# A change to a kernel

A Trainium2 kernel in raw Bass. Each change is traced through the code before it is run; then its result is given, and at the end why.

## The inputs

From the reference program:

~~~python
D_MODEL = 1024
BATCH = 1
SEQ = 256
DEPTH = 2
DEC_BATCH = 8
DEC_SEQ = 8
PAST_LEN = 1024
PAGE_SIZE = 128
HEAD_DIM = 64
N_MIX_HEADS = D_MODEL // HEAD_DIM
A_HEADS = 6
B_HEADS = 5
C_HEADS = N_MIX_HEADS - A_HEADS - B_HEADS
C_DK = 64
C_DV = HEAD_DIM
D_MIX = (A_HEADS + B_HEADS) * HEAD_DIM + C_HEADS * C_DV
D_FF = 2816
MOBA_BLOCK = 256
MOBA_TOPK = 3
MOBA_Q_BLOCK = 16
FOX_Q_BLOCK = 128
HGRN_CHUNK = 64
ROPE_THETA = 10000.0
FOX_BIAS_INIT = 2.0
EPS = 1e-6
NEG_BIG = -1e30
IN_SPLIT_SIZES = (A_HEADS * HEAD_DIM,) * 3 + (B_HEADS * HEAD_DIM,) * 3 + (B_HEADS,) + (C_HEADS * C_DK, C_HEADS * C_DK, C_HEADS * C_DV, C_HEADS * C_DV)
D_IN = sum(IN_SPLIT_SIZES)
kernel_name = 'hymba_moba_fox_hgrn2_macaron_step'
~~~

The reference program's inputs, by name, type and shape:

~~~text
x_prompt: float32 [1, 256, 1024]
x_sample: float32 [8, 8, 1024]
cache_moba_k: float32 [2, 80, 128, 6, 64]
cache_moba_v: float32 [2, 80, 128, 6, 64]
cache_fox_k: float32 [2, 80, 128, 5, 64]
cache_fox_v: float32 [2, 80, 128, 5, 64]
cache_fox_logf: float32 [2, 80, 128, 5]
state_hgrn: float32 [2, 8, 5, 64, 64]
page_table: int32 [8, 8]
norm_ffn1_g: float32 [2, 1024]
ffn1_w_gate: float32 [2, 1024, 2816]
ffn1_w_up: float32 [2, 1024, 2816]
ffn1_w_down: float32 [2, 2816, 1024]
norm_mix_g: float32 [2, 1024]
w_in: float32 [2, 1024, 3397]
fox_f_bias: float32 [2, 5]
hgrn_lb_logits: float32 [2, 320]
hgrn_norm_g: float32 [2, 64]
w_out: float32 [2, 1024, 1024]
norm_ffn2_g: float32 [2, 1024]
ffn2_w_gate: float32 [2, 1024, 2816]
ffn2_w_up: float32 [2, 1024, 2816]
ffn2_w_down: float32 [2, 2816, 1024]
norm_final_g: float32 [1024]
~~~

## The kernel

This version passes the check below. Parts that the changes do not touch are left out, as marked.

~~~python
import itertools
from contextlib import ExitStack
import numpy as np
import concourse.bass as bass
from concourse import mybir
F32 = mybir.dt.float32
F32R = mybir.dt.float32r
I32 = mybir.dt.int32
U32 = mybir.dt.uint32
ALU = mybir.AluOpType
ACT = mybir.ActivationFunctionType
AX = mybir.AxisListType
ds = bass.ds
D, SEQ, DEPTH, DB, DS = 1024, 256, 2, 8, 8
# ... lines 15 to 17 left out
NS = DB * DS
NT = SEQ + NS
KT_D = D // 128
FT = FF // 128
# ... lines 22 to 29 left out
ROWS = 112
LEVELS = 7
_THIRD = [0, 128, 192]
_col = {}
_c = 0
for _n, _w in (("qa", AW), ("ka", AW), ("va", AW), ("qf", BW), ("kf", BW), ("vf", BW), ("ff", BH),
               ("qc", BW), ("fc", BW), ("ic", BW), ("gc", BW)):
# ... lines 37 to 51 stand in the diff
              ("fox_k_prompt", "fox_k_sample", BW), ("fox_v_prompt", "fox_v_sample", BW))
KEY_OUTS, VALUE_OUTS = (0, 2), (1, 3)
ROW_GROUPS = ("ka", "kf", "va", "vf", "ic")
ROPED = [T["qa"] + j for j in range(3)] + [T["ka"] + j for j in range(3)]
HEADS = [(h // 2, h % 2) for h in range(AH + BH)]
HEADS5 = [(0, 0), (0, 1), (1, 0), (1, 1), (2, 1)]
ORD = [0, 2, 1, 3, 4]
HCOL = [0, 64, 128, 192, 320]
GU, DOWN, WIN, WOUT = FT // 2, 6, WIN_CHUNKS // 2, 4
OFF = {"ffn1": 0, "down1": GU, "win": GU + DOWN, "wout": GU + DOWN + WIN,
       "ffn2": GU + DOWN + WIN + WOUT, "down2": 2 * GU + DOWN + WIN + WOUT}
USES = 2 * GU + 2 * DOWN + WIN + WOUT
C, _w0 = {}, 0
for _n, _w in (("ident", 128), ("ones", 128), ("blk", 128), ("perm", 128), ("cos", NT), ("sin", NT),
# ... lines 66 to 68 left out
    C[_n] = (_w0, _w)
    _w0 += _w
NC_COLS = _w0
def constants():
# ... lines 73 to 115 left out
    for e, (g, at) in enumerate(((0, 0), (0, 8), (1, 0), (1, 8), (0, 16))):
        bsel[64 + e, g, at:at + DS] = 1.0
# ... lines 118 to 128 left out
    for L in range(DEPTH):
# ... lines 130 to 152 left out
UNIT = {name: n for n, name in enumerate(ring_units())}
# ... lines 154 to 156 left out
def ring_reads():
    reads, previous, done, last = {}, {}, {}, {}
    for name in ring_units():
        bank, act = ring_bank(*name), read_by_act(name)
        done[bank, act] = done.get((bank, act), 0) + 1
        reads[name] = done[bank, act]
# ... lines 163 to 166 left out
class Chain:
    def __init__(self, eng, sem):
        self.eng, self.sem, self.base, self.n = eng, sem, 0, 0
    def mark(self, ins):
        self.n += 1
        return ins.then_inc(self.sem, 1)
    def catch_up(self):
        self.eng.wait_ge(self.sem, self.base + self.n)
    def link(self, ins):
        self.mark(ins)
# ... lines 177 to 183 left out
def trunk(nc, a, outs):
    ctx = ExitStack()
    with ctx:
        def sb(name, shape, dt=F32, into=ctx):
            return into.enter_context(nc.sbuf_tensor(name, shape, dt))
        def sem(name):
            return ctx.enter_context(nc.semaphore(name))
# ... lines 191 to 205 left out
        rstd = sb("rstd", [128, NT])
# ... lines 207 to 210 left out
        raw = [sb(f"raw{s}", [128, 8, 256]) for s in range(2)]
# ... lines 212 to 215 left out
        with ExitStack() as r0:
            whi.append(sb("whi1", [128, 8, 256], F32R, r0))
            wlo.append(sb("wlo1", [128, 8, 256], F32R, r0))
# ... lines 219 to 227 left out
        P = sb("P", [128, 32 * NT + 64])
        pt = lambda n: P[:, n * NT:(n + 1) * NT]
# ... lines 230 to 257 left out
        mixed = P[:, T["va"] * NT:(T["va"] + 8) * NT].rearrange("p (j t) -> p j t", j=8)
# ... lines 259 to 268 left out
        spread_values = [x[0:NS, 0:512] for x in (b[0], P[:, T["qc"] * NT:], P[:, T["fc"] * NT:], b[3], b[2])]
        a_blocks = idle[:, 2352:2352 + CH * 256].rearrange("p (h t) -> p h t", h=CH)
        a_cross = idle[:, 0:CH * 128].rearrange("p (h t) -> p h t", h=CH)
        PS = ctx.enter_context(nc.psum_tensor("PS", [128, 8, 512], F32))
# ... lines 273 to 283 left out
        vector_step, scalar_step = sem("vector_step"), sem("scalar_step")
        raw_in = [sem(f"raw_in{s}") for s in range(2)]
        hi_done = [sem(f"hi_done{s}") for s in range(2)]
        split_done = [sem(f"split_done{s}") for s in range(2)]
        w_free = [sem(f"weights_free{s}") for s in range(2)]
        gate_ready, gate_scaled, silu_done, up_ready, up_used, h_done = (
            sem(n) for n in ("gate_ready", "gate_scaled", "silu_done", "up_ready", "up_used", "h_done"))
        acc_ready, acc_used = sem("acc_ready"), sem("acc_used")
# ... lines 292 to 297 stand in the diff
        rows_turned, rows_copied_dve, rows_copied_act = sem("rows_turned"), sem("rows_copied_dve"), sem("rows_copied_act")
        prompt_scores_ready, prompt_probs_ready, prompt_probs_turned, prompt_probs_copied, prompt_out_ready, prompt_out_copied, prompt_max_ready, prompt_exp_ready, prompt_scores_read = (
            sem(n) for n in ("prompt_scores_ready", "prompt_probs_ready", "prompt_probs_turned", "prompt_probs_copied", "prompt_out_ready", "prompt_out_copied",
                             "prompt_max_ready", "prompt_exp_ready", "prompt_scores_read"))
        rec_own_sums_done = sem("rec_own_sums_done")
        rec_sigmoids_ready, rec_qk_ready, rec_logf_ready = (sem(n) for n in ("rec_sigmoids_ready", "rec_qk_ready", "rec_logf_ready"))
        decay_logs_ready, decays_ready, level_factors_ready, level_products_ready, level_products_taken, cross_products_copied = (sem(n) for n in ("decay_logs_ready", "decays_ready", "level_factors_ready", "level_products_ready", "level_products_taken", "cross_products_copied"))
# ... lines 305 to 335 left out
        def tile_done(eng, j, first_ready, n, s, use):
            if j == 0:
                eng.wait_ge(first_ready, n + 1)
            else:
                eng.wait_ge(w_free[s], use + 2)
# ... lines 341 to 343 left out
        def _(sp):
            def fill(s, use, parts):
                sp.wait_ge(split_done[s], use + 1)
                for n, (dst, src) in enumerate(parts):
                    ins = sp.dma_start(dst, src)
                    ins.then_inc(raw_in[s], 16 if len(parts) == 2 else 32)
            def gu_chunk(f, L, i):
                u = L * USES + OFF[f"ffn{f + 1}"] + i
                for s, w in ((0, wg[f]), (1, wu[f])):
                    fill(s, u, [(raw[s][:, :, :], gu_v(w)[:, ds(L * 8, 8), ds(i * 256, 256)])])
            def down_chunks(f, L):
                wdv = wd[f].rearrange("l (k p) n -> p (l k) n", p=128)
                with sp.Fori(0, 2) as m:
                    for n in range(6):
                        dp, kk = divmod(n, 3)
                        nk = 8 if kk < 2 else FT - 16
                        fill(n % 2, L * USES + OFF[f"down{f + 1}"] + m * 3 + n // 2,
                             [(raw[n % 2][:, 0:nk, :], wdv[:, ds(L * FT + kk * 8, nk), ds(m * 512 + dp * 256, 256)])])
            def wout_chunks(L, m):
                u = L * USES + OFF["wout"] + m
                rows = lambda r0, n: a["w_out"][ds(L, 1), r0:r0 + n, ds(m * 256, 256)]
                fill(0, u, [(raw[0][:, 0:5, :], rows(0, 640).rearrange("l (k p) n -> p (l k) n", p=128))])
                sp.wait_ge(split_done[1], u + 1)
                sp.dma_start(raw[1][0:64, 0, :], rows(640, 64).rearrange("l p n -> (l p) n")).then_inc(wout_in, 16)
                fill(1, u, [(raw[1][64:128, 0, :], rows(960, 64).rearrange("l p n -> (l p) n")),
                            (raw[1][:, 1:3, :], rows(704, 256).rearrange("l (k p) n -> p (l k) n", p=128))])
# ... lines 370 to 375 left out
            sp.dma_start(pages[:, :], a["page_table"].rearrange("(o b) n -> o (b n)", o=1)).then_inc(page_table_in, 16)
            sp.dma_start(K[:, 128:], a["consts"][:, 128:]).then_inc(tables_in, 16)
            sp.wait_ge(page_table_in, 16)
            for L in range(DEPTH):
                with sp.Fori(1, GU) as i:
                    gu_chunk(0, L, i)
                down_chunks(0, L)
# ... lines 383 to 391 stand in the diff
                    Q, s = L * DB + q, pg % 4
                    if q == 0 and pg < 4:
                        for w in range(2):
                            sp.wait_ge(split_done[w], L * USES + OFF["wout"] + 1)
                    else:
                        block, a_ = divmod(Q * NPG + pg - 4, 2)
                        sp.wait_ge(keys_turned, 3 * block + 2 + a_)
                    page = sp.value_load(pages[0:1, q * NPG + pg:q * NPG + pg + 1], min_val=0, max_val=NPOOL - 1)
                    sp.dma_start(key_pages[:, s, 0:AW], kmv[:, ds(page + L * NPOOL, 1), :].rearrange("p a c -> p (a c)")).then_inc(k_in[s], 16)
                    sp.dma_start(key_pages[:, s, AW:AW + BW], kfv[:, ds(page + L * NPOOL, 1), :].rearrange("p a c -> p (a c)")).then_inc(k_in[s], 16)
                def store_tokens(groups):
                    for g in groups:
                        op, os, w = TOKEN_OUTS[g]
                        pv = outs[op].rearrange("l b (n p) h d -> p (l b n) (h d)", p=128)
                        sv = outs[os].rearrange("l b t h d -> l (b t) (h d)")
# ... lines 407 to 413 stand in the diff
                                     ).then_inc(states_in, 16)
                sp.wait_ge(forget_copied, L + 1)
                sp.wait_ge(rows_copied_dve, L * 8 + 3)
                sp.wait_ge(rows_copied_act, L * 7 + 3)
                store_tokens(KEY_OUTS)
                sp.dma_start(outs["fox_logf_prompt"].rearrange("l b (n p) h -> p (l b n) h", p=128)[:, ds(L * 2, 2), :],
                             tokf[:, 0:2, :]).then_inc(out_tok, 16)
                sp.dma_start(outs["fox_logf_sample"].rearrange("l b t h -> l (b t) h")[ds(L, 1), :, :].rearrange("l t h -> (l t) h"),
# ... lines 422 to 427 left out
                for pg, g in zip((6, 7), VALUE_OUTS):
# ... lines 429 to 435 left out
                for j, (hs, p0) in enumerate(((0, 0), (2, 0), (4, 64))):
                    nh = 2 - p0 // 64
                    sp.dma_start(outs["hgrn_state_prompt"][ds(L, 1), 0, hs:hs + nh, :, :].rearrange("l h d e -> (l h d) e"),
                                 prompt_state[p0:128, j, :]).then_inc(out_st, 16)
                    sp.dma_start(outs["hgrn_state_sample"][ds(L, 1), :, hs:hs + nh, :, :].rearrange("l b h d e -> (l h d) b e"),
# ... lines 441 to 448 left out
                for s, w in ((0, wg[0]), (1, wu[0])):
                    fill(s, L * USES + USES, [(raw[s][:, :, :], gu_v(w)[:, ds(nl * 8, 8), 0:256])])
# ... lines 451 to 459 left out
            for s in range(2):
                sp.wait_ge(raw_in[s], 32 * (DEPTH * USES + 1))
        @block.gpsimd
        def _(pool):
# ... lines 464 to 474 left out
            for L in range(DEPTH):
# ... lines 476 to 481 left out
                    pg = 2 * (n % 2)
                    pool.tensor_copy(key_pages[:, pg:pg + 2, AW + BW:AW + BW + BH], past_of[:, L, q, 2 * n:2 * n + 2, :]).then_inc(past_in, 1)
                def load_values(q, half):
                    for pg in range(4 * half, 4 * half + 4):
                        pool.wait_ge(values_used, (L * DB + q) * NPG + pg + 1)
                        page = pool.value_load(pages[0:1, q * NPG + pg:q * NPG + pg + 1], min_val=0, max_val=NPOOL - 1)
                        pool.dma_start(value_pages[:, pg, 0:AW], vmv[:, ds(page + L * NPOOL, 1), :].rearrange("p a c -> p (a c)")).then_inc(v_in[pg], 16)
# ... lines 489 to 495 stand in the diff
                pool.memset(a_blocks[:, :, :], 0.0).then_inc(products_cleared, 1)
                add_past(2)
                for i in range(BLOCKS):
                    q, n = divmod(i, NBLK)
                    if i + 3 < BLOCKS:
                        add_past(i + 3)
                    if n >= 2 and q >= 1:
                        load_values(q, n - 2)
# ... lines 504 to 511 stand in the diff
                ch.link(act.activation(junk[:, :], cst("eps"), ACT.Sqrt))
                act.wait_ge(ms_ready, w + 1)
                act.activation(rstd[:, :], PS[:, 7, 0:NT], ACT.Sqrt, bias=cst("eps"), scale=1.0 / D).then_inc(rms_ready, 1)
            def split_x(w, dst, k):
                if w == 0:
                    act.wait_ge(x_ready, k + 1)
                else:
# ... lines 519 to 523 left out
            def gate_up(f, L, i):
                u = L * USES + OFF[f"ffn{f + 1}"] + i
                n = L * 2 * FT + f * FT + i * 2
                silu(n, 0)
                hi(0, u + 1)
                silu(n + 1, 1)
            def ffn(f, L, after):
                w0 = L * 3 + 2 * f
                u0 = L * USES + OFF[f"ffn{f + 1}"]
                hi(1, u0)
                norm(w0)
                hi(0, u0 + 1)
                for j in range(2):
                    silu(L * 2 * FT + f * FT + j, j)
                with act.Fori(1, GU) as i:
                    hi(1, u0 + i)
                    gate_up(f, L, i)
                u0 = L * USES + OFF[f"down{f + 1}"]
                for n in range(12):
                    hi((n + 1) % 2, u0 + (n + 1) // 2)
                    if n % 3 == 2 and after is not None:
# ... lines 545 to 547 left out
            with nc.allow_non_contiguous_dma(reason="small parameters"):
                for l in range(DEPTH):
                    for w, name in enumerate(("norm_ffn1_g", "norm_mix_g", "norm_ffn2_g")):
# ... lines 551 to 553 left out
                for l in range(DEPTH):
                    for j in range(3):
                        act.dma_start(lbt[:, l, j:j + 1], a["hgrn_lb_logits"][l, _THIRD[j]:_THIRD[j] + 128].rearrange("(p o) -> p o", o=1)).then_inc(small_in, 16)
# ... lines 557 to 563 left out
            hi(0, 0)
# ... lines 565 to 568 left out
            for L in range(DEPTH):
                ffn(0, L, xh)
                hi(1, L * USES + OFF["win"])
                norm(L * 3 + 1)
                def copy_rows(m):
                    g, tt = divmod(m, 3)
                    r = 128 if tt < 2 else NS
# ... lines 576 to 585 stand in the diff
                        act.activation(tmp[2][0:BH, :], tmp[1][0:BH, :], ACT.Exp, scale=-1.0).then_inc(z_exp, 1)
                        act.wait_ge(z_ready, L * 2 + 2)
                        act.activation(tmp[1][0:BH, :], tmp[2][0:BH, :], ACT.Ln).then_inc(z_exp, 1)
                    if c == 10:
                        copy_rows(1)
# ... lines 591 to 614 stand in the diff
                def copy_keys(i, u):
                    bank = ring_bank(L, "keys", i, u)
                    act.wait_ge(keys_turned, (L * BLOCKS + i) * 3 + u + 1)
                    if L * BLOCKS + i >= 2:
                        act.wait_ge(block_scores_done, L * BLOCKS + i - 1)
                    act.activation(keys_t[i % 2][:, 4 * u:4 * u + 4, :], PS[:, bank, :].rearrange("p (j c) -> p j c", j=4), ACT.Copy).then_inc(read_act[bank], 1)
                def block_exp(i):
# ... lines 622 to 736 left out
                hi(0, L * USES + OFF["wout"], 5)
                act.wait_ge(outputs_copied, (L + 1) * DB)
                act.activation(oh[:, :, SEQ:NT], mixed[:, :, SEQ:NT], ACT.Copy).then_inc(out_hi_ready, 1)
                for p in range(4):
                    u = L * USES + OFF["wout"] + p
                    act.wait_ge(wout_in, 16 * (L * 4 + p + 1))
                    hi(1, u, 3)
                    hi(0, u + 1, 5 if p < 3 else 8)
# ... lines 745 to 749 left out
        def _(dve):
# ... lines 751 to 755 left out
            def lo(s, use, nk=8, w=256):
                dve.wait_ge(hi_done[s], use + 1)
                dve.tensor_tensor(wlo[s][:, 0:nk, 0:w], raw[s][:, 0:nk, 0:w], whi[s][:, 0:nk, 0:w].bitcast(F32), ALU.subtract).then_inc(split_done[s], 1)
            def norm(w):
                dve.wait_ge(rms_ready, w + 1)
                dve.reciprocal(rstd[:, :], rstd[:, :]).then_inc(rstd_ready, 1)
            def low(w, k, hs, ls):
                dve.wait_ge(xh_ready, w * KT_D + k + 1)
                dve.scalar_tensor_tensor(ls[:, k, :], xt(k), gains[:, w * 8 + k:w * 8 + k + 1], hs[:, k, :].bitcast(F32),
                                         ALU.mult, ALU.subtract).then_inc(xl_ready, 1)
            def square(k):
                link(dve.tensor_tensor(tmp[2][:, :], xt(k), xt(k), ALU.mult))
                link(dve.tensor_tensor(sqsum[:, :], sqsum[:, :], tmp[2][:, :], ALU.add))
            def accumulate(w, p, scale, s, use, after):
                for j in range(2):
                    k = 2 * p + j
                    tile_done(dve, j, acc_ready, (w - 1) * 4 + p, s, use)
                    dve.scalar_tensor_tensor(xt(k), PS[:, 4 + k % 4, 0:NT], scale, xt(k), ALU.mult, ALU.add).then_inc(acc_used, 1)
# ... lines 774 to 776 left out
                    if after is not None:
                        low(w, k, *after)
                    if j == 1:
                        square(k)
            def ffn(f, L, after):
                w0 = L * 3 + 2 * f
                u0 = L * USES + OFF[f"ffn{f + 1}"]
                def gate(i, j):
                    tile_done(dve, j, gate_ready, L * 2 * GU + f * GU + i, 0, u0 + i)
                    dve.tensor_tensor(tmp[j][:, :], PS[:, j, 0:NT], rstd[:, :], ALU.mult).then_inc(gate_scaled, 1)
                def up(i, j):
# ... lines 788 to 790 left out
                    dve.tensor_tensor(tmp[2 + j][:, :], tmp[j][:, :], PS[:, 2 + j, 0:NT], ALU.mult).then_inc(up_used, 1)
                    dve.wait_ge(up_used, n + 3)
                    hs, ls = hh[:, ds(i * 2 + j, 1), :], hl[:, ds(i * 2 + j, 1), :]
                    t = tmp[2 + j][:, :].rearrange("p (o t) -> p o t", o=1)
                    link(dve.tensor_tensor(tmp[2 + j][:, :], tmp[2 + j][:, :], rstd[:, :], ALU.mult))
                    link(dve.tensor_scalar(hs, t, 1.0, None, ALU.mult))
# ... lines 797 to 818 left out
                u0 = L * USES + OFF[f"down{f + 1}"]
# ... lines 820 to 824 left out
            for s, n in ((split_done[0], 1), (split_done[1], 1), (w_free[0], 1), (w_free[1], 1), (gate_scaled, 2), (up_used, 2), (acc_used, 4),
                         (win_used, 4), (values_used, NPG)):
# ... lines 827 to 846 left out
            for k in range(KT_D):
                low(0, k, xh, xl)
# ... lines 849 to 877 left out
            for L in range(DEPTH):
                ffn(0, L, (xh, xl))
                lo(1, L * USES + OFF["win"])
# ... lines 881 to 883 left out
                def rope(n):
# ... lines 885 to 887 left out
                    link(dve.scalar_tensor_tensor(t1[:, :], pt(ROPED[n]), sc, cst("cos"), ALU.mult, ALU.mult))
                    link(dve.scalar_tensor_tensor(t2[:, :], PS[:, 4 + n % 2, 0:NT], sc, cst("sin"), ALU.mult, ALU.mult))
                    dve.tensor_tensor(pt(ROPED[n]), t1[:, :], t2[:, :], ALU.add).then_inc(roped, 1)
                z, e1, e2 = (tmp[j][0:BH, :] for j in range(3))
                def forget_logits():
                    dve.wait_ge(roped, L * 6 + 6)
                    link(dve.tensor_scalar(z, pt(T["ff"])[0:BH, :], fb[:, L:L + 1], None, ALU.add))
                    dve.scalar_tensor_tensor(e1, z, -1.0, z, ALU.mult, ALU.max).then_inc(z_ready, 1)
# ... lines 896 to 898 left out
                def forget_logs():
                    dve.wait_ge(z_exp, L * 2 + 2)
                    link(dve.scalar_tensor_tensor(pt(T["ff"])[0:BH, :], z, 0.0, e1, ALU.min, ALU.subtract))
                    dve.tensor_tensor_scan(ncn[:, 0:NT], cst("reset")[0:BH, :], pt(T["ff"])[0:BH, :], 0.0, ALU.mult, ALU.subtract).then_inc(lf_ready, 1)
                def copy_rows(m):
                    g, tt = divmod(m, 3)
                    r = 128 if tt < 2 else NS
                    dve.wait_ge(rows_turned, L * 15 + m + 1)
                    dve.tensor_copy(tok(tt)[0:r, ROW_AT[g]:ROW_AT[g] + 384], PS[0:r, 6, 0:384]).then_inc(rows_copied_dve, 1)
# ... lines 908 to 922 left out
                def decode_queries():
# ... lines 924 to 927 left out
                    turned = lambda r, j0, at: qz[r, :, j0, at:at + DS].rearrange("p b j t -> p j b t")
# ... lines 929 to 950 left out
                q3, g3, k3 = p3(T["qc"]), p3(T["gc"]), p3(T["fc"])
                def rec_queries():
                    dve.wait_ge(rec_sigmoids_ready, L * 3 + 1)
                    ch.mark(dve.tensor_tensor(q3, q3, V(1), ALU.mult))
                def rec_gates():
                    dve.wait_ge(rec_sigmoids_ready, L * 3 + 3)
                    link(dve.tensor_tensor(g3, g3, V(2), ALU.mult))
                def rec_keys(j):
                    dve.wait_ge(rec_logf_ready, L * 3 + 3)
                    t = pt(T["fc"] + j)
                    ch.mark(dve.tensor_scalar(t, t, lbt[:, L, 3 + j:4 + j], None, ALU.mult))
                    ch.mark(dve.tensor_tensor_scan(V(2)[:, j, :], cst("reset"), V(0)[:, j, :], 0.0, ALU.mult, ALU.add))
                def projected(t):
                    c, j = divmod(t, 2)
                    u = L * USES + OFF["win"] + c // 2
                    if t == WIN_TILES - 1:
# ... lines 967 to 973 stand in the diff
                        later_pages()
                    if t == 7 and L == 0:
                        past_sums()
                    if t == 11 and L == 0:
                        lower_bounds()
                    if 9 <= t < 15:
                        rope(t - 9)
# ... lines 981 to 984 left out
                    if t == 17:
                        forget_logs()
                        copy_rows(0)
                    if t == 18:
                        copy_rows(2)
                        decode_queries()
                    if t == 19:
                        copy_rows(4)
                        new_mask()
                    if t == 20:
# ... lines 995 to 1028 stand in the diff
                    if L * BLOCKS + i >= 2:
                        dve.wait_ge(block_scores_done, L * BLOCKS + i - 1)
                    dve.tensor_copy(keys_t[i % 2][:, 4 * u:4 * u + 4, :], PS[:, bank, :].rearrange("p (j c) -> p j c", j=4)).then_inc(read_dve[bank], 1)
                copy_rows(12)
                copy_keys(0, 1)
                copy_rows(14)
                rec_keys(2)
                ch.mark(dve.memset(a_samples[:, :, :], 0.0))
# ... lines 1037 to 1044 left out
                def gates(q):
# ... lines 1046 to 1048 left out
                    link(dve.scalar_tensor_tensor(gate_sums[:, 2, :], gate_sums[:, 0, :], gate_sums[:, 1, 0:1], cst("place")[0:64, :], ALU.is_equal, ALU.mult))
                    link(dve.tensor_reduce(gate_sums[:, 3, 0:1], gate_sums[:, 2, :], AX.X, ALU.max))
                    link(dve.tensor_scalar(gate_bias[0:64, 0:NBLK], gate_sums[:, 2, :], gate_sums[:, 3, 0:1], NEG, ALU.is_equal, ALU.mult))
                    link(dve.tensor_tensor(masked_max[:, :], gate_bias[:, :], minus_max[:, q, :], ALU.subtract))
                    dve.tensor_reduce(row_stats[:, 0:1], masked_max[:, :], AX.X, ALU.max, negate=True).then_inc(row_max_ready, 1)
                def norms(q):
# ... lines 1055 to 1057 left out
                    link(dve.tensor_tensor(exp_sums[:, q, :], exp_sums[:, q, :], factors[:, :], ALU.mult))
# ... lines 1059 to 1070 left out
                def scale_outputs(q):
# ... lines 1072 to 1076 left out
                    dve.tensor_scalar(out_rows, PS[0:ROWS, bank, 0:256], row_stats[:, 1:2], None, ALU.mult).then_inc(read_dve[bank], 1)
                def copy_outputs(q):
                    bank = ring_bank(L, "out", q)
                    dve.wait_ge(outputs_turned, L * DB + q + 1)
                    cols = slice(SEQ + DS * q, SEQ + DS * q + DS)
                    half = slice(0, 64), slice(64, 128)
                    every = lambda r, c, n, w: PS[r, bank, c:c + n * w].rearrange("p (j c) -> p j c", c=w)[:, :, 0:DS]
                    ch.mark(dve.tensor_copy(mixed[half[0], 1:5, cols], every(half[0], 0, 4, 32)))
                    ch.mark(dve.tensor_copy(mixed[half[1], 1:5, cols], every(half[1], 8, 4, 32)))
                    ch.mark(dve.tensor_copy(mixed[half[0], 0:6:5, cols], every(half[0], ROWS + 16, 2, 64)))
                    dve.tensor_copy(mixed[half[1], 0, cols], PS[half[1], bank, ROWS + 48:ROWS + 56]).then_inc(read_dve[bank], 1)
# ... lines 1088 to 1101 left out
                def prompt_norm(n):
# ... lines 1103 to 1106 left out
                    dve.tensor_scalar(c[:, 0:128], c[:, 0:128], x[:, 0:1], None, ALU.mult).then_inc(prompt_probs_ready, 1)
                    dve.tensor_scalar(c[:, 128:384], c[:, 128:384], x[:, 1:2], None, ALU.mult).then_inc(prompt_probs_ready, 1)
# ... lines 1109 to 1136 left out
                def take(n):
# ... lines 1138 to 1142 left out
                    for hf, (a0, a1) in enumerate(((0, 2), (2, 5))):
# ... lines 1144 to 1165 left out
                def level_factors(l):
                    h, (dv, cv, qv, kv, gv) = level_views(l)
                    dve.wait_ge(decays_ready, L * 19 + 2 * l + 2)
                    ch.mark(dve.tensor_tensor(gv[..., h:2 * h], dv[..., h:2 * h], qv[..., h:2 * h], ALU.mult))
                    ch.mark(dve.tensor_tensor(gv[..., 0:h], dv[..., 0:h], kv[..., 0:h], ALU.mult))
# ... lines 1171 to 1178 left out
                def end_keys():
                    dve.wait_ge(decays_ready, L * 19 + 17)
                    link(dve.tensor_tensor(q_decayed[:, :, :], q_decayed[:, :, :], q3[:, :, SEQ:NT], ALU.mult))
                    dve.wait_ge(decays_ready, L * 19 + 19)
                    link(dve.tensor_tensor(V(1), V(3), k3, ALU.mult))
# ... lines 1184 to 1190 left out
                def spread():
                    dve.wait_ge(level_products_ready, L * 9 + 9)
                    for e in range(CH):
                        dve.tensor_tensor(spread_values[e].rearrange("p (b e) -> p b e", b=DB),
                                          toks[0:NS, 4 * 384 + HCOL[e]:4 * 384 + HCOL[e] + 64].rearrange("p (o e) -> p o e", o=1).to_broadcast([NS, DB, 64]),
                                          cst("seqof")[0:NS, :].rearrange("p (b o) -> p b o", o=1).to_broadcast([NS, DB, 64]),
                                          ALU.mult).then_inc(spread_values_ready, 1)
                def copy_prompt_state():
# ... lines 1199 to 1206 left out
                    for j in range(3):
                        r, n = (slice(0, 128), 128) if j < 2 else (slice(64, 128), 64)
                        ch.mark(dve.tensor_tensor(states[r, j, :, :], states[r, j, :, :],
                                                  state_decay[r, j, :].rearrange("p (b o) -> p b o", o=1).to_broadcast([n, DB, 64]), ALU.mult))
# ... lines 1211 to 1220 left out
                def rec_outputs():
                    dve.wait_ge(rec_rstd_ready, L + 1)
                    for j in range(3):
                        ch.mark(dve.scalar_tensor_tensor(V(4)[:, j, :], PS[:, 5 + j, 0:NT], gh[:, L:L + 1], V(3)[:, j, :], ALU.mult, ALU.mult))
                    ch.catch_up()
                    ch.mark(dve.tensor_tensor(mixed[:, 6:8, :], V(4)[:, 0:2, :], g3[:, 0:2, :], ALU.mult))
                    dve.tensor_tensor(mixed[64:128, 5, :], V(4)[64:128, 2, :], g3[64:128, 2, :], ALU.mult).then_inc(rec_out_done, 1)
# ... lines 1228 to 1289 left out
                lo(0, L * USES + OFF["wout"], 5)
# ... lines 1291 to 1294 left out
                for p in range(4):
                    u = L * USES + OFF["wout"] + p
# ... lines 1297 to 1303 left out
            for k in range(KT_D):
                ins = dve.scalar_tensor_tensor(xt(k), xt(k), gains[:, DEPTH * 24 + k:DEPTH * 24 + k + 1], rstd[:, :], ALU.mult, ALU.mult)
                ins.then_inc(y_scaled, 1)
# ... lines 1307 to 1312 left out
        def _(te):
            ident = cst("ident")
            def dense(out, wslot, cols, rhs, ktiles, start, stop, x_ready=None):
                hs, ls = rhs
                last = None
                for n, (kt, at, r) in enumerate(ktiles):
                    if x_ready is not None:
                        te.wait_ge(x_ready[0], x_ready[1] + n + 1)
                    for m, (w, x) in enumerate(((whi, hs), (wlo, hs), (whi, ls))):
                        last = te.matmul(out, w[wslot][r, kt, cols], x[r, at, :],
# ... lines 1323 to 1328 left out
            def chunk(s, use):
                te.wait_ge(split_done[s], use + 2)
            def ffn(f, L):
# ... lines 1332 to 1334 left out
                u0 = L * USES + OFF[f"ffn{f + 1}"]
# ... lines 1336 to 1351 left out
                u0 = L * USES + OFF[f"down{f + 1}"]
                with te.Fori(0, 2) as m:
                    for n in range(6):
# ... lines 1355 to 1359 left out
                        for j in range(2):
# ... lines 1361 to 1366 left out
                            elif kk == 2:
# ... lines 1368 to 1384 left out
                        last = te.transpose(PS[:, 4 + l, h * G:(h + 1) * G], past_logf[l].rearrange("p (k h) -> p h k", h=BH)[:, h, :], ident[0:G, 0:G])
                    last.then_inc(past_logf_turned, 1)
            def sum_past():
                te.wait_ge(later_pages_ready, 1)
                for l in range(DEPTH):
                    te.matmul(PS[:, 6 + l, 0:320], cst("later"), tok(0)[:, l * 320:(l + 1) * 320], start=True, stop=False)
                    te.matmul(PS[:, 6 + l, 0:320], cst("ones"), tok(1)[:, l * 320:(l + 1) * 320], start=False, stop=True).then_inc(past_sums_ready, 1)
# ... lines 1392 to 1399 stand in the diff
                def turn_rows(m):
                    g, tt = divmod(m, 3)
                    t0 = T[ROW_GROUPS[g]]
# ... lines 1403 to 1409 stand in the diff
                    r = 128 if tt < 2 else NS
                    for j in range(3):
                        at = (t0 + j) * NT + tt * 128
                        last = te.transpose(PS[0:r, 6 + m % 2, 128 * j:128 * j + 128], P[:, at:at + r], ident)
                    last.then_inc(rows_turned, 1)
                def turn_forget():
                    te.wait_ge(lf_ready, L + 1)
                    te.wait_ge(roped, L * 6 + 6)
                    settle(te)
                    for tt in range(3):
                        at, r = T["ff"] * NT + tt * 128, 128 if tt < 2 else NS
                        te.transpose(PS[0:r, 5, 8 * tt:8 * tt + BH], P[0:BH, at:at + r], ident[0:BH, 0:BH])
                    te.transpose(PS[0:NS, 5, 24:24 + BH], ncn[:, SEQ:NT], ident[0:BH, 0:BH]).then_inc(forget_turned, 1)
                def new_scores():
# ... lines 1424 to 1426 left out
                    new_keys = lambda pr: pt(T["ka"] + pr)[:, SEQ:NT]
# ... lines 1428 to 1431 left out
                    te.matmul(PS[0:NS, 5, 128:192], new_keys(5)[0:64], qz[0:64, :, 5, 16:24], start=True, stop=True).then_inc(new_scores_ready, 1)
                def turn_new_scores():
                    te.wait_ge(new_scores_masked, L + 1)
                    for b_ in range(DB):
                        last = te.transpose(PS[0:ROWS, 4, 64 * b_:64 * b_ + 64], newb[:, b_, :], ident[0:NS, 0:NS])
                    last.then_inc(new_scores_turned, 1)
                for t in range(WIN_TILES):
# ... lines 1439 to 1445 stand in the diff
                    if t == 0:
                        norm(L * 3 + 1)
                    if t == 3 and L == 0:
                        turn_past()
                    if t == 7 and L == 0:
                        sum_past()
                    if 9 <= t < 15:
                        rotate(t - 9)
                    if 17 <= t < 20:
                        turn_rows(2 * t - 34)
                        turn_rows(2 * t - 33)
                    if t == 20:
# ... lines 1458 to 1476 stand in the diff
                    settle(te)
                    return ring_bank(*name)
                def turn_keys(i, u):
                    q, n = divmod(i, NBLK)
                    bank = ring(L, "keys", i, u)
                    for j in range(4):
                        a_, pr = divmod(4 * u + j, 6)
# ... lines 1484 to 1490 left out
                turn_rows(12)
                turn_rows(13)
                for u in range(3):
                    turn_keys(0, u)
                turn_rows(14)
                def block_scores(i):
# ... lines 1497 to 1503 left out
                    o = [PS[32 * g:32 * g + w, 3 + n % 2, 256 * (n // 2):256 * (n // 2) + 256] for g, w in enumerate(GROUP_ROWS)]
                    k = keys_t[i % 2][:, :, :].rearrange("p (a j) c -> p j a c", a=2)
                    for m in range(2):
                        for g, w in enumerate(GROUP_ROWS):
# ... lines 1508 to 1521 left out
                def values(q):
# ... lines 1523 to 1526 left out
                    groups = [slice(32 * g, 32 * g + w) for g, w in enumerate(GROUP_ROWS)]
                    for pg in range(NPG):
                        te.wait_ge(v_in[pg], Q * 32 + 32)
                        for g, c in enumerate(GROUP_PAIR):
                            te.matmul(PS[groups[g], bank, 0:128], weight_cols[:, pg, groups[g]], value_pages[:, pg, c:c + 128], start=pg == 0, stop=False, skip_group_check=True)
                        for g, (c, to) in enumerate(GROUP_REST):
# ... lines 1533 to 1535 left out
                    for g, c in enumerate(GROUP_PAIR):
                        te.matmul(PS[groups[g], bank, 0:128], weight_cols[0:NS, NPG, groups[g]], new_value(c)[:, 0:128], start=False, stop=True, skip_group_check=True)
                    for g, (c, to) in enumerate(GROUP_REST):
# ... lines 1539 to 1546 left out
                def prompt_scores(h):
                    hf = h % 2
                    r = slice(64 * hf, 64 * hf + 64)
                    qt, kt = pt(T["qa"] + h // 2), pt(T["ka"] + h // 2)
# ... lines 1551 to 1582 left out
                def products(n):
# ... lines 1584 to 1593 left out
                    for at, h in enumerate(ORD):
                        j, hf = HEADS5[h]
                        r = slice(64 * hf, 64 * hf + 64)
                        a0 = at - 2 * hf
                        if n == 0:
                            kk, qq = pt(T["fc"] + j)[r, :], pt(T["qc"] + j)[r, :]
                            for t in range(2):
                                c = 256 * (at % 2) + 128 * t
                                jobs[hf].append((PS[:, 5 + at // 2, c:c + 128], kk[:, 128 * t:128 * t + 128], qq[:, 128 * t:128 * t + 128]))
                            o = PS[0:NS, 7, 256 + NS * a0:256 + NS * a0 + NS] if hf else PS[0:NS, bank, NS * a0:NS * a0 + NS]
                            jobs[hf].append((o, kk[:, SEQ:NT], qq[:, SEQ:NT]))
                            continue
                        kq = V_(4 if n % 2 == 1 else 0, j)[r, :]
                        if n == 8:
                            jobs[hf].append((PS[:, 5 + hf, 128 * a0:128 * a0 + 128], kq[:, 0:128], kq[:, 128:256]))
# ... lines 1609 to 1611 left out
                        for t in range(2):
                            c = 128 * a0 + 64 * t
                            jobs[hf].append((PS[:, 5 + hf, c:c + 64], kq[:, 128 * t:128 * t + 128], late(kq[:, 128 * t:128 * t + 128])))
                        if n < 4:
                            c = 2 * w // 2 + 32 * a0
                            jobs[hf].append((PS[0:NS, 5 + hf, c:c + 32], kq[:, SEQ:NT], late(kq[:, SEQ:NT])))
                    for pair in itertools.zip_longest(*jobs):
                        for job in pair:
                            if job is not None:
# ... lines 1621 to 1632 left out
                def rec_own_sums():
# ... lines 1634 to 1636 left out
                    for j in range(3):
                        pair = [(PS[64 * hf:64 * hf + 64, 5 + j, :], ORD.index(h), 4 * 384 + 128 * j + 64 * hf) for jj, hf, h in VH if jj == j]
                        for o, at, c in pair:
                            te.matmul(o[:, 0:128], tok(0)[:, c:c + 64], a_blocks[:, at, 0:128], start=True, stop=True)
                        for o, at, c in pair:
                            te.matmul(o[:, 128:256], tok(0)[:, c:c + 64], a_cross[:, at, :], start=True, stop=False)
                        for o, at, c in pair:
                            te.matmul(o[:, 128:256], tok(1)[:, c:c + 64], a_blocks[:, at, 128:256], start=False, stop=True)
                        for o, at, c in pair:
                            last = te.matmul(o[:, 256:320], toks[0:NS, c:c + 64], a_samples[:, at, :], start=True, stop=False, skip_group_check=True)
# ... lines 1647 to 1657 left out
                def prompt_states():
# ... lines 1659 to 1661 left out
                    for e, (j, hf) in enumerate(HEADS5):
# ... lines 1663 to 1667 left out
                def state_products():
                    te.wait_ge(*was_read(L, "end_keys", 2))
                    te.wait_ge(spread_values_ready, L * CH + CH)
                    for j in range(3):
                        bank = ring(L, "states", j)
                        for e, (je, hf) in enumerate(HEADS5):
# ... lines 1674 to 1721 left out
                with te.Fori(0, 2) as m:
                    for dp in range(2):
                        for s in range(2):
                            chunk(s, L * USES + OFF["wout"] + m * 2 + dp)
# ... lines 1726 to 1729 left out
                            for j in range(2):
# ... lines 1731 to 1735 left out
                                elif s == 1:
# ... lines 1737 to 1740 left out
            for n in range(6):
                tt, hf = divmod(n, 2)
                for k in range(4):
                    at = (4 * hf + k) * NT + tt * 128
                    last = te.transpose(PS[:, n, 128 * k:128 * k + 128], X[:, at:at + 128], ident)
# ... lines 1746 to 1756 left out
def kernel(**inputs):
# ... lines 1758 to 1768 left out
    return tuple(r.results[0]["out_" + n] for n, _ in OUTS)
~~~

## The check

Each version is built for the chip and then run in the instruction-level simulator with its race detector on. The run must end, and the outputs must be finite and agree with the reference within bounds. A version can fail by a data race, a semaphore race, a deadlock, NaN or inf, wrong values, a read of memory that it has not written, or a refusal by the build. The simulator fills memory that was never written with NaN and refuses most reads of bytes that still belong to an earlier tile.

## Change 1, to the kernel above

~~~diff
--- before.py
+++ after.py
@@ -37,15 +37,16 @@
     _col[_n] = _c
     _c += _w
 D_IN = _c
-TILES, T = [], {}
-for _n in ("qa", "qf", "ka", "kf", "ff", "qc", "fc", "gc", "va", "vf", "ic"):
-    T[_n] = len(TILES)
-    if _n == "ff":
-        TILES += [_col[_n]]
-    elif _n in ("qa", "ka", "va", "qf", "kf", "vf"):
-        TILES += [_col[_n] + 128 * j for j in range(3)]
-    else:
-        TILES += [_col[_n] + _THIRD[j] for j in range(3)]
+T = {_n: _j for _j, _n in zip((0, 3, 6, 9, 12, 13, 16, 19, 22, 25, 28), ("qa", "qf", "ka", "kf", "ff", "qc", "fc", "gc", "va", "vf", "ic"))}
+def _whole(n, *js):
+    return [((_col[n] + 128 * j,), (T[n] + j,)) for j in js]
+def _shared(low, high, at=256):
+    return [((_col[low] + at, _col[high] + 256), (T[low] + at // 128, T[high] + 2))]
+TILES = (_whole("qa", 0, 1, 2) + _whole("qf", 0, 1) + _shared("qf", "qc") + _whole("ka", 0, 1, 2) + _whole("kf", 0, 1) + _shared("kf", "fc") +
+         _shared("ff", "gc", 0) + _whole("qc", 0, 1) + _whole("fc", 0, 1) + _whole("gc", 0, 1) +
+         _whole("va", 0, 1, 2) + _whole("vf", 0, 1) + _shared("vf", "ic") + _whole("ic", 0, 1))
+SHARED_CHUNKS = [_t // 2 for _t, (_cols, _) in enumerate(TILES) if len(_cols) == 2]
+PROJECTED = {_n: 1 + max(_t for _t, (_, _to) in enumerate(TILES) for _s in _to if T[_n] <= _s < T[_n] + (1 if _n == "ff" else 3)) for _n in T}
 WIN_TILES = len(TILES)
 WIN_CHUNKS = (WIN_TILES + 1) // 2
 TOKEN_OUTS = (("moba_k_prompt", "moba_k_sample", AW), ("moba_v_prompt", "moba_v_sample", AW),
@@ -292,6 +293,7 @@
         ms_ready, sqsum_ready, rstd_ready, x_ready, y_scaled, xh_ready, xl_ready, rms_ready = (
             sem(n) for n in ("ms_ready", "sqsum_ready", "rstd_ready", "x_ready", "y_scaled", "xh_ready", "xl_ready", "rms_ready"))
         win_ready, win_used = sem("win_ready"), sem("win_used")
+        second_half_in = [sem(f"second_half_in{n}") for n in range(2)]
         rot_ready, roped = sem("rot_ready"), sem("roped")
         qf_scaled = sem("qf_scaled")
         z_ready, z_exp, lf_ready = sem("z_ready"), sem("z_ln"), sem("lf_ready")
@@ -383,9 +385,16 @@
                 winv = a["w_in"].rearrange("l (k p) n -> p (l k) n", p=128)
                 for c in range(WIN_CHUNKS):
                     s = c % 2
-                    fill(s, L * USES + OFF["win"] + c // 2,
-                         [(raw[s][:, :, 128 * j:128 * j + 128],
-                           winv[:, ds(L * 8, 8), TILES[2 * c + j]:TILES[2 * c + j] + 128]) for j in range(min(2, WIN_TILES - 2 * c))])
+                    parts, second = [], None
+                    for j in range(min(2, WIN_TILES - 2 * c)):
+                        cols, _ = TILES[2 * c + j]
+                        w = 128 // len(cols)
+                        parts.append((raw[s][:, :, 128 * j:128 * j + w], winv[:, ds(L * 8, 8), cols[0]:cols[0] + w]))
+                        if len(cols) == 2:
+                            second = raw[s][:, :, 128 * j + 64:128 * j + 128], winv[:, ds(L * 8, 8), cols[1]:cols[1] + 64]
+                    fill(s, L * USES + OFF["win"] + c // 2, parts)
+                    if second is not None:
+                        sp.dma_start(*second).then_inc(second_half_in[s], 16)
                 kmv = a["cache_moba_k"].rearrange("l n p h d -> p (l n) (h d)")
                 kfv = a["cache_fox_k"].rearrange("l n p h d -> p (l n) (h d)")
                 def key_page(q, pg):
@@ -407,7 +416,7 @@
                         sp.dma_start(pv[:, ds(L * 2, 2), :], tokp[:, 0:2, g * 384:g * 384 + w]).then_inc(out_tok, 16)
                         sp.dma_start(sv[ds(L, 1), :, :].rearrange("l t c -> (l t) c"), toks[0:NS, g * 384:g * 384 + w]).then_inc(out_tok, 16)
                 def load_states():
-                    sp.wait_ge(win_used, L * 32 + 36)
+                    sp.wait_ge(win_used, L * (WIN_TILES + 1) + WIN_TILES + 5)
                     for j, hs in enumerate((0, 2, 3)):
                         sp.dma_start(states[:, j, :, :],
                                      a["state_hgrn"][ds(L, 1), :, hs:hs + 2, :, :].rearrange("l b h d e -> (l h d) b e")
@@ -489,7 +498,7 @@
                         pool.dma_start(value_pages[:, pg, AW:AW + BW], vfv[:, ds(page + L * NPOOL, 1), :].rearrange("p a c -> p (a c)")).then_inc(v_in[pg], 16)
                 add_past(0)
                 add_past(1)
-                pool.wait_ge(win_used, L * 32 + 36)
+                pool.wait_ge(win_used, L * (WIN_TILES + 1) + WIN_TILES + 5)
                 settle(pool)
                 load_values(0, 0)
                 load_values(0, 1)
@@ -504,8 +513,10 @@
         @block.scalar
         def _(act):
             ch = Chain(act, scalar_step)
-            def hi(s, use, nk=8, w=256):
+            def hi(s, use, nk=8, w=256, halves=0):
                 act.wait_ge(raw_in[s], (use + 1) * 32)
+                if halves:
+                    act.wait_ge(second_half_in[s], halves * 16)
                 act.wait_ge(w_free[s], use + 1)
                 act.activation(whi[s][:, 0:nk, 0:w], raw[s][:, 0:nk, 0:w], ACT.Copy).then_inc(hi_done[s], 1)
             def norm(w):
@@ -576,10 +587,12 @@
                     act.wait_ge(rows_turned, L * 15 + m + 1)
                     act.activation(tok(tt)[0:r, ROW_AT[g]:ROW_AT[g] + 384], PS[0:r, 7, 0:384], ACT.Copy).then_inc(rows_copied_act, 1)
                 of = lambda n: b[n][:, :].rearrange("p (j t) -> p j t", j=3)
+                done = lambda n: L * (WIN_TILES + 1) + 4 + PROJECTED[n]
                 for c in range(2, WIN_CHUNKS):
-                    hi(c % 2, L * USES + OFF["win"] + c // 2, 8, 256 if c < WIN_CHUNKS - 1 else 128)
+                    hi(c % 2, L * USES + OFF["win"] + c // 2, 8, 256 if c < WIN_CHUNKS - 1 else 128,
+                       L * sum(n % 2 == c % 2 for n in SHARED_CHUNKS) + sum(n % 2 == c % 2 and n <= c for n in SHARED_CHUNKS) if c in SHARED_CHUNKS else 0)
                     if c == 7:
-                        act.wait_ge(win_used, L * 32 + 4 + 6)
+                        act.wait_ge(win_used, done("qf"))
                         act.activation(p3(T["qf"]), p3(T["qf"]), ACT.Copy, scale=SCALE).then_inc(qf_scaled, 1)
                     if c == 9:
                         act.wait_ge(z_ready, L * 2 + 1)
@@ -591,24 +604,23 @@
                         copy_rows(3)
                     if c == 11:
                         copy_rows(5)
-                        act.wait_ge(win_used, L * 32 + 4 + 16)
+                        act.wait_ge(win_used, done("qc"))
                         act.activation(of(1), p3(T["qc"]), ACT.Sigmoid).then_inc(rec_sigmoids_ready, 1)
                     if c == 12:
                         if L == 0:
                             act.wait_ge(lb_diff, 1)
                             act.activation(lbt[:, 1, 0:3], lbt[:, 1, 0:3], ACT.Sigmoid).then_inc(lb_sig, 1)
-                        act.wait_ge(win_used, L * 32 + 4 + 19)
+                        act.wait_ge(win_used, done("fc"))
                         ch.link(act.activation(of(3), p3(T["fc"]), ACT.Sigmoid))
                         act.activation(p3(T["fc"]), p3(T["fc"]), ACT.Sigmoid, scale=-1.0).then_inc(rec_sigmoids_ready, 1)
-                        act.wait_ge(win_used, L * 32 + 4 + 22)
+                        act.wait_ge(win_used, done("gc"))
                         act.activation(of(2), p3(T["gc"]), ACT.Sigmoid).then_inc(rec_sigmoids_ready, 1)
                     if c == 13:
+                        copy_rows(7)
                         act.wait_ge(lower_bounds_ready, 1)
                         for j in range(3):
                             act.activation(b[0][:, j * NT:(j + 1) * NT], b[3][:, j * NT:(j + 1) * NT], ACT.Ln,
                                            bias=lbt[:, L, j:j + 1], scale=lbt[:, L, 3 + j:4 + j]).then_inc(rec_logf_ready, 1)
-                    if c == 14:
-                        copy_rows(7)
                 copy_rows(9)
                 copy_rows(11)
                 copy_rows(13)
@@ -967,7 +979,10 @@
                         dve.wait_ge(w_free[c % 2], u + 2)
                     else:
                         tile_done(dve, j, win_ready, L * (WIN_CHUNKS - 1) + c, c % 2, u)
-                    dve.tensor_tensor(pt(t), PS[:, t % 4, 0:NT], rstd[:, :], ALU.mult).then_inc(win_used, 1)
+                    slots = TILES[t][1]
+                    for at in slots:
+                        ins = dve.tensor_tensor(pt(at), PS[:, t % 4, 0:NT], rstd[:, :], ALU.mult)
+                    ins.then_inc(win_used, 1)
                 for t in range(WIN_TILES):
                     projected(t)
                     if t == 3 and L == 0:
@@ -995,34 +1010,30 @@
                         copy_forget()
                     if t == 21:
                         new_forget()
+                        rec_queries()
                     if t == 22:
                         mask_new_scores()
                     if t == 23:
+                        copy_rows(6)
                         if L == 0:
                             dve.wait_ge(lb_sig, 1)
                             link(dve.tensor_scalar(lbt[:, :, 3:6], lbt[:, :, 0:3], -1.0, 1.0, ALU.mult, ALU.add))
                             give(lower_bounds_ready)
-                        rec_queries()
                     if t == 24:
+                        copy_rows(8)
                         copy_new_scores()
                     if t == 25:
                         rec_gates()
-                    if t == 26:
-                        copy_rows(6)
+                        copy_rows(10)
                         rec_keys(0)
-                    if t == 27:
-                        copy_rows(8)
                     if t % 2 == 1 and t // 2 + 2 < WIN_CHUNKS:
                         c = t // 2 + 2
                         lo(c % 2, L * USES + OFF["win"] + c // 2, 8, 256 if c < WIN_CHUNKS - 1 else 128)
-                    if t == 27:
+                    if t == 23:
                         link(dve.memset(key_pages[:, :, AW + BW:], 0.0))
                         give(pads_cleared)
-                    if t == 28:
-                        copy_rows(10)
-                    if t == 29:
-                        rec_keys(1)
                 give(win_used)
+                rec_keys(1)
                 def copy_keys(i, u):
                     bank = ring_bank(L, "keys", i, u)
                     dve.wait_ge(keys_turned, (L * BLOCKS + i) * 3 + u + 1)
@@ -1392,8 +1403,9 @@
             te.wait_ge(tables_in, 16)
             for L in range(DEPTH):
                 ffn(0, L)
+                done = lambda n: L * (WIN_TILES + 1) + 4 + PROJECTED[n]
                 def rotate(n):
-                    te.wait_ge(win_used, L * 32 + 4 + ROPED[n] + 1)
+                    te.wait_ge(win_used, done("qa" if n < 3 else "ka"))
                     if n >= 2:
                         te.wait_ge(roped, L * 6 + n - 1)
                     te.matmul(PS[:, 4 + n % 2, 0:NT], cst("perm"), pt(ROPED[n]), start=True, stop=True).then_inc(rot_ready, 1)
@@ -1403,7 +1415,7 @@
                     if g == 0:
                         te.wait_ge(roped, L * 6 + 6)
                     else:
-                        te.wait_ge(win_used, L * 32 + 4 + t0 + 3)
+                        te.wait_ge(win_used, done(ROW_GROUPS[g]))
                     if m >= 2:
                         te.wait_ge(rows_copied_act if m % 2 else rows_copied_dve, L * (7 if m % 2 else 8) + m // 2)
                     settle(te)
@@ -1439,7 +1451,7 @@
                     c, j = divmod(t, 2)
                     if j == 0:
                         chunk(c % 2, L * USES + OFF["win"] + c // 2)
-                    te.wait_ge(win_used, L * 32 + t + 1)
+                    te.wait_ge(win_used, L * (WIN_TILES + 1) + t + 1)
                     dense(PS[:, t % 4, 0:NT], c % 2, slice(128 * j, 128 * j + 128), (xh, xl),
                           [(k, k, ALLR) for k in range(KT_D)], True, True,
                           (xl_ready, (L * 3 + 1) * KT_D) if t == 0 else None).then_inc(w_free[c % 2] if j or t == WIN_TILES - 1 else win_ready, 1)
@@ -1458,19 +1470,17 @@
                         turn_forget()
                     if t == 22:
                         new_scores()
+                    if t == 23:
+                        turn_rows(6)
+                        turn_rows(7)
                     if t == 24:
                         turn_new_scores()
-                    if t == 26:
-                        turn_rows(6)
-                        turn_rows(7)
-                    if t == 27:
                         turn_rows(8)
-                    if t == 28:
+                    if t == 25:
                         turn_rows(9)
                         turn_rows(10)
-                    if t == 29:
-                        turn_rows(11)
-                te.wait_ge(win_used, L * 32 + 36)
+                turn_rows(11)
+                te.wait_ge(win_used, L * (WIN_TILES + 1) + WIN_TILES + 5)
                 def ring(*name):
                     if PREVIOUS[name]:
                         te.wait_ge(*was_read(*PREVIOUS[name]))
~~~

### Trace

Step 1, inventory.
- Tables: `T` becomes fixed slots; `TILES` becomes pairs (columns, slots); `SHARED_CHUNKS` and `PROJECTED` are new; `WIN_TILES`, `WIN_CHUNKS`, `OFF`, `USES` follow.
- New semaphores `second_half_in[0..1]`.
- SP: chunk fill from `cols`, with an extra DMA into `raw[s][:, :, 128j+64:128j+128]`; new constant in `load_states`.
- Pool: same constant.
- ACT: `hi` gets `halves`; waits use `done(...)`; `copy_rows(7)` moves from c=14 to c=13.
- DVE: `projected` writes each slot of a tile; `copy_rows(6/8/10)`, `rec_queries`, `rec_keys(0/1)` and the pad memset move.
- PE: waits in `rotate`, `turn_rows` and the tile loop; `turn_rows(6..11)` move; banks 6 and 7.

Step 2, tile list. Columns: qa 0, ka 384, va 768, qf 1152, kf 1472, vf 1792, ff 2112, qc 2117, fc 2437, ic 2757, gc 3077. Tiles: qa 0-2, qf 3-4, qf/qc 5, ka 6-8, kf 9-10, kf/fc 11, ff/gc 12, qc 13-14, fc 15-16, gc 17-18, va 19-21, vf 22-23, vf/ic 24, ic 25-26. That is 27 tiles and 14 chunks, formerly 31 and 16. Both give an even chunk count with a single tile in the last, so `WIN_CHUNKS // 2` is 7 uses per slot. Every slot 0..30 is written: 5 and 15, 11 and 18, 12 and 21, 27 and 30 by the shared tiles.

Step 3, are the right heads in the right halves? `_THIRD[2]` is 192, so the old third tile had head 3 low and head 4 high. The new one has columns 256..319 high, which is head 4, and foreign finite data low. `HEADS5` takes `(2, 1)`, `HCOL[4]` is 320, `rec_outputs` writes `mixed[64:128, 5, :]`, and the prompt state is stored from `p0 = 64`. The low half never reaches a result there. For qf, kf and vf the low half holds head 4 and the stored width is `BW` = 320. `z` reads ff rows 0:5. Sigmoid of the foreign low half is finite, and `_THIRD`-loaded lower bounds still cover those rows, so the Ln argument keeps its form. Whether some omitted product contracts over a low half is not printed.

Step 4, DMA counts. Chunk 2: two parts, 16 each, so `raw_in` rises by 32; the second half counts separately. Chunk 13: one part, 32. `SHARED_CHUNKS` = [2, 5, 6, 12]. `halves` for even slots is 3L+1, 3L+2, 3L+3 at c=2, 6, 12; for odd, L+1 at c=5. Can increments of two chunks mix? Chunk 6's fill waits `split_done[0]`, whose `lo` waits `hi_done`, and that `hi` waited for chunk 2's second half. Only one is in flight per slot, as the Trainium skill's DMA page demands. Chunks 0 and 1 are not shared, so the calls outside the loop need no `halves`.

Step 5, `win_used`. Start 4, plus 27, plus one `give` is 32. `WIN_TILES + 5` = 32. Layer 1 starts at 28 + 4. Tile t of PE waits 28L+t+1, meaning tile t-4 evacuated. `win_ready` rises 13 per layer (j=0 of chunks 0..12), matching `L * (WIN_CHUNKS - 1) + c`. Counts agree.

Step 6, `PROJECTED`: qa 3, qf 6, ka 9, kf 12, ff 13, qc 15, fc 17, gc 19, va 22, vf 25, ic 27. `rotate(3)` at t=12 needs 4+9, published by tile 8. Forget logits follow `roped` 6 (t=14), later than tile 12.

Step 7, the double write. For tile 5 DVE issues the write of slot 5 and then of slot 15, with `ins.then_inc(win_used, 1)` on the second only. Can ACT's scale of qf, released at 4+6, meet the slot 5 write unfinished? VectorE is a strict FIFO; the stale reads that the Trainium skill warns of on the Vector engine page come from the immediately next operation starting early, whereas this increment comes at completion of a later 320-column operation. The same holds for PE reusing bank 1 after both reads. The two instructions read PSUM and write disjoint slots. This rests on in-order completion, as the passing `copy_outputs` also appears to, with only its last reader incrementing `read_dve`; the omitted `settle` clouds that comparison.

Step 8, the moved row turns. PE at t=23: `turn_rows(6)` needs va (26) and `rows_copied_dve` 3 (m=0,2,4 copied by t=19); `turn_rows(7)` needs `rows_copied_act` 3, given at c=11. DVE at t=23 copies 6, giving 4; PE at t=24 turns 8 with 4. At t=25 `turn_rows(9)` needs vf, 29, from tile 24, and `rows_copied_act` 4 from c=13; `turn_rows(10)` needs 5, from copy 8. `turn_rows(11)` needs copy 9, which ACT does after its loop, waiting only on turn 9. `turn_rows(12)` needs six DVE copies: 0,2,4,6,8,10. Even turns use bank 6, odd turns bank 7, and dense uses 0..3, so no bank conflict arises.

Step 9, is there a cycle? ACT c=13: `hi` waits for PE tile 23, then signals `hi_done` before `copy_rows(7)`. DVE t=23: copy 6, wait `lb_sig` (ACT c=12, which needs only tile 18 and `lb_diff`), then `lower_bounds_ready`, then `lo` for chunk 13. PE t=24 uses chunk 12, split at DVE t=21. At t=24 DVE's `copy_rows(8)` waits for a PE turn placed after `turn_new_scores`, whose mask came at t=22. At t=25 `rec_gates` needs three sigmoids, one from c=11 and two from c=12, and `rec_keys(0)` needs the Ln that follows `lower_bounds_ready`. Every edge points backwards.

Step 10, vector-side hazards. `rec_queries` at t=21 waits for the sigmoid that itself waited `done("qc")`, ordering projection before the multiply. `rec_gates` is linked before `rec_keys(0)` overwrites `V(2)`. `rec_keys(1)` now follows `give(win_used)`; does a released reader touch its slots? `rec_keys(2)` already came after it, and `V(0)`, `V(2)` and fc stay live for the recurrence; the allocations of `states` and `value_pages` are left out.

Step 11, pad memset. SP page loads wait for both last win splits, which suggests `key_pages` reuses raw space. The last `lo` is now c=13 at t=23, and the memset stands after it in the same iteration, as it formerly stood after the t=27 one. The position fits the new last chunk.

Step 12, early slots. Slot 15 is now written at t=5, 18 at t=11, 21 at t=12, 30 at t=24. At L=0 the past-page sums run until t=7 and use buffers whose definitions are left out; an overlay with slot 15 cannot be decided from the print. FFN hidden data is past its last PE read once tile 0 exists.

Step 13, weighing. Counts, halves and schedule all close. The riskiest new access is the unsignalled first write in `projected`, closed by in-order VectorE completion before `ins.then_inc(win_used, 1)`. What remains is the unprinted aliasing of the early slots. The forecast is a pass, with a data race the most likely alternative.

Verdict before the run: it passes the check (chance of passing: 73 in 100).

### Result

The version passed the check. It also gave the right result on a Trainium2 chip.

## Why change 1 passed

A near version failed with a semaphore race:

~~~text
SemaphoreRace: Activation (I-6252) waits for semaphore $144 second_half_in >= 32, which can be met by SP (I-150) (incremented it to 32) and also by SP (I-154) (incremented it to 48): on hardware the wait may pass after either.
~~~

From that version to this one:

~~~diff
--- before.py
+++ after.py
@@ -46,5 +46,5 @@
          _shared("ff", "gc", 0) + _whole("qc", 0, 1) + _whole("fc", 0, 1) + _whole("gc", 0, 1) +
          _whole("va", 0, 1, 2) + _whole("vf", 0, 1) + _shared("vf", "ic") + _whole("ic", 0, 1))
-SHARED_TILES = [_t for _t, (_cols, _) in enumerate(TILES) if len(_cols) == 2]
+SHARED_CHUNKS = [_t // 2 for _t, (_cols, _) in enumerate(TILES) if len(_cols) == 2]
 PROJECTED = {_n: 1 + max(_t for _t, (_, _to) in enumerate(TILES) for _s in _to if T[_n] <= _s < T[_n] + (1 if _n == "ff" else 3)) for _n in T}
 WIN_TILES = len(TILES)
@@ -293,5 +293,6 @@
         ms_ready, sqsum_ready, rstd_ready, x_ready, y_scaled, xh_ready, xl_ready, rms_ready = (
             sem(n) for n in ("ms_ready", "sqsum_ready", "rstd_ready", "x_ready", "y_scaled", "xh_ready", "xl_ready", "rms_ready"))
-        win_ready, win_used, second_half_in = sem("win_ready"), sem("win_used"), sem("second_half_in")
+        win_ready, win_used = sem("win_ready"), sem("win_used")
+        second_half_in = [sem(f"second_half_in{n}") for n in range(2)]
         rot_ready, roped = sem("rot_ready"), sem("roped")
         qf_scaled = sem("qf_scaled")
@@ -394,5 +395,5 @@
                     fill(s, L * USES + OFF["win"] + c // 2, parts)
                     if second is not None:
-                        sp.dma_start(*second).then_inc(second_half_in, 16)
+                        sp.dma_start(*second).then_inc(second_half_in[s], 16)
                 kmv = a["cache_moba_k"].rearrange("l n p h d -> p (l n) (h d)")
                 kfv = a["cache_fox_k"].rearrange("l n p h d -> p (l n) (h d)")
@@ -516,5 +517,5 @@
                 act.wait_ge(raw_in[s], (use + 1) * 32)
                 if halves:
-                    act.wait_ge(second_half_in, halves * 16)
+                    act.wait_ge(second_half_in[s], halves * 16)
                 act.wait_ge(w_free[s], use + 1)
                 act.activation(whi[s][:, 0:nk, 0:w], raw[s][:, 0:nk, 0:w], ACT.Copy).then_inc(hi_done[s], 1)
@@ -590,5 +591,5 @@
                 for c in range(2, WIN_CHUNKS):
                     hi(c % 2, L * USES + OFF["win"] + c // 2, 8, 256 if c < WIN_CHUNKS - 1 else 128,
-                       sum(t < 2 * c + 2 for t in SHARED_TILES) + L * len(SHARED_TILES) if any(t // 2 == c for t in SHARED_TILES) else 0)
+                       L * sum(n % 2 == c % 2 for n in SHARED_CHUNKS) + sum(n % 2 == c % 2 and n <= c for n in SHARED_CHUNKS) if c in SHARED_CHUNKS else 0)
                     if c == 7:
                         act.wait_ge(win_used, done("qf"))
~~~

The fragile place is the extra half-column DMA, counted apart from `raw_in`. Shared tiles 5, 11, 12 and 24 lie in chunks 2, 5, 6 and 12, and each adds 16.

In the near version all four used one `second_half_in`. The printed wait, `>= 32`, is chunk 5's: `sum(t < 2 * c + 2 for t in SHARED_TILES)` is 2 in layer 0. Chunk 6 fills slot 0. Its fill waits only for the slot 0 splits up to chunk 4, not for chunk 5's `hi`. Its second half can therefore be in flight beside chunk 5's, and the message gives the increment to 48 as another that can meet the wait. Likely I-150 is chunk 5's DMA and I-154 chunk 6's; the message names no chunk.

Now `second_half_in[s]` and the wait counts go by slot. Slot 0 waits for 16, 32 and 48 in layer 0, at chunks 2, 6 and 12; slot 1 waits for 16 at chunk 5. Chunk 6's `fill` needs `split_done[0]` to count chunk 4's split, which follows chunk 2's `hi` and its wait. The next increment of a slot is thus always ordered behind the previous wait.

The message gives the race. The DMA page gives the rule: one semaphore per in-flight slot, not one per stream. The new version also ran right on a chip.

The trace in hindsight. The forecast was right. Step 4 decided it: its counts recompute, and it asks whether increments of two chunks can mix. Step 9 is false in one place: ACT c=12 "needs only tile 18 and `lb_diff`". Before `lb_sig` ACT runs `hi` for chunk 12, which waits on `w_free[0]` for chunk 10, so PE tile 21; tile 18 belongs to `done("gc")`, which stands after `lb_sig`. Tile 21 is still earlier than t=23, so no cycle arises. The result clears steps 7 and 12, the double write and the early slots, for this checker. Steps 3, 10, 11 and 12 leaned on left-out lines.

To carry over. When extra DMAs on alternating buffers get their own completion semaphore and each is waited for by itself, not in one total, check that each one is issued only after the wait for the previous increment of that semaphore, or after that increment itself has arrived; if the buffers advance independently, count per buffer.
